# A change to a kernel

A Trainium2 kernel in raw Bass. Each change is traced through the code before it is run; then its result is given, and at the end why.

## The inputs

From the reference program:

~~~python
D_MODEL = 1024
BATCH = 1
SEQ = 1024
DEPTH = 1
DEC_BATCH = 8
DEC_SEQ = 4
PAST_LEN = 8192
PAGE_SIZE = 128
CONV_WIDTH = D_MODEL
CONV_K = 3
GDN_HEADS = 8
GDN_DK = 128
GDN_DV = 128
GDN_CONV_K = 4
GDN_CHUNK = 64
GDN_QK = GDN_HEADS * GDN_DK
GDN_V = GDN_HEADS * GDN_DV
GDN_CONV_CH = 2 * GDN_QK + GDN_V
MEM_TOKENS = 256
MEM_HEADS = 4
MEM_HEAD_DIM = D_MODEL // MEM_HEADS
MEM_Q = MEM_HEADS * MEM_HEAD_DIM
PEER_HEADS = 8
PEER_N_KEYS = 128
PEER_N_EXPERTS = PEER_N_KEYS * PEER_N_KEYS
PEER_D_KEY = 256
PEER_D_HALF = PEER_D_KEY // 2
PEER_TOPK = 16
PEER_BLOCK = 256
N_BRANCHES = 3
EPS = 1e-6
SPLITS = (CONV_WIDTH, CONV_WIDTH, CONV_WIDTH,
          GDN_QK, GDN_QK, GDN_V, GDN_V, GDN_HEADS, GDN_HEADS,
          MEM_Q, N_BRANCHES * D_MODEL)
IN_COLS = 3 * CONV_WIDTH + 2 * GDN_QK + 2 * GDN_V + 2 * GDN_HEADS + MEM_Q + N_BRANCHES * D_MODEL
kernel_name = 'hybrid_conv_gdn_mem_peer_step'
~~~

The reference program's inputs, by name, type and shape:

~~~text
x_prompt: float32 [1, 1024, 1024]
x_sample: float32 [8, 4, 1024]
mem_prompt: float32 [1, 256, 1024]
cache_mem_k: float32 [1, 8, 256, 4, 256]
cache_mem_v: float32 [1, 8, 256, 4, 256]
state_conv: float32 [1, 8, 2, 1024]
state_gdn_conv: float32 [1, 8, 3, 3072]
state_gdn: float32 [1, 8, 8, 128, 128]
norm_mix_g: float32 [1, 1024]
w_in: float32 [1, 1024, 11280]
conv_w: float32 [1, 3, 1024]
gdn_conv_w: float32 [1, 4, 3072]
gdn_a_log: float32 [1, 8]
gdn_dt_bias: float32 [1, 8]
gdn_norm_g: float32 [1, 128]
mem_norm_g: float32 [1, 1024]
w_mem_kv: float32 [1, 1024, 2048]
w_br_conv: float32 [1, 1024, 1024]
w_br_gdn: float32 [1, 1024, 1024]
w_br_mem: float32 [1, 1024, 1024]
w_out: float32 [1, 1024, 1024]
norm_ffn_g: float32 [1, 1024]
peer_w_q: float32 [1, 1024, 2048]
peer_sub_keys: float32 [1, 2, 8, 128, 128]
peer_u: float32 [1, 16384, 1024]
peer_v: float32 [1, 16384, 1024]
final_norm_g: float32 [1024]
~~~

## The kernel

This version passes the check below. Parts that the changes do not touch are left out, as marked.

~~~python
from contextlib import ExitStack
import concourse.bass as bass
from concourse import mybir
P = 128
F32 = mybir.dt.float32
F32R = mybir.dt.float32r
I32 = mybir.dt.int32
U32 = mybir.dt.uint32
ALU = mybir.AluOpType
ACT = mybir.ActivationFunctionType
X = mybir.AxisListType.X
ds = bass.ds
D = 1024
KT = D // P
# ... lines 15 to 17 left out
N = TP + NS
NCH = 3
CH = N // NCH
NT = 9
# ... lines 22 to 26 left out
TOPK = 16
# ... lines 28 to 35 left out
MIX, FFN, FINAL, MEM = range(4)
# ... lines 37 to 40 left out
def chunk(c):
    return slice(c * CH, (c + 1) * CH)
# ... lines 43 to 46 left out
        ps = ctx.enter_context(nc.psum_tensor("ps_const", [P, 2, 512], F32))
# ... lines 48 to 112 left out
def turn_rows(nc, k, rows_dram, xT, n_tiles, name, save=None):
    total = rows_dram.shape[0]
    with ExitStack() as ctx:
        rows = ctx.enter_context(nc.sbuf_tensor(name + "_rows", [P, 2, D], F32))
        ps = ctx.enter_context(nc.psum_tensor(name + "_ps", [P, 2, 2, 512], F32))
        landed = [nc.alloc_semaphore(f"{name}_landed{s}") for s in range(2)]
# ... lines 119 to 152 left out
def norm_channels(nc, k, xT, gain, width, name, high=None, low=None, out=None, wt=None, first_tiles=()):
# ... lines 154 to 156 left out
        sq = ctx.enter_context(nc.sbuf_tensor(name + "_sq", [P, 2, width], F32))
        root = ctx.enter_context(nc.sbuf_tensor(name + "_root", [P, width], F32))
        rinv = ctx.enter_context(nc.sbuf_tensor(name + "_rinv", [P, width], F32))
        full = out if out is not None else ctx.enter_context(nc.sbuf_tensor(name + "_full", [P, 2, width], F32))
        ps = ctx.enter_context(nc.psum_tensor(name + "_ps", [P, nch, 512], F32))
        squared = nc.alloc_semaphore(name + "_squared")
        summed = nc.alloc_semaphore(name + "_summed")
        rooted = nc.alloc_semaphore(name + "_rooted")
        inverted = nc.alloc_semaphore(name + "_inverted")
        normed = nc.alloc_semaphore(name + "_normed")
        high_made = nc.alloc_semaphore(name + "_high")
        low_made = nc.alloc_semaphore(name + "_low")
# ... lines 169 to 219 left out
        def sem(n):
            return nc.alloc_semaphore(f"{name}_{n}")
# ... lines 222 to 225 left out
        self.landed = [sem("landed0"), sem("landed1")]
        self.high_made = sem("high_made")
        self.low_made = sem("low_made")
        self.product_done = sem("product_done")
        self.passed = sem("passed")
    def allocate(self, nc, ctx, name):
        self.raw = ctx.enter_context(nc.sbuf_tensor(name + "_raw", [P, 2, KT, P], F32))
        self.high = [ctx.enter_context(nc.sbuf_tensor(f"{name}_high{s}", [P, KT, P], F32R)) for s in range(2)]
        self.low = [ctx.enter_context(nc.sbuf_tensor(f"{name}_low{s}", [P, KT, P], F32R)) for s in range(2)]
def load_weights(sp, wt, dram, column, w, s, first=False):
    if not first:
        sp.wait_ge(wt.low_made, w - 1)
    sp.dma_start(wt.raw[:, s, :, :], dram[:, ds(column, P)].rearrange("(k p) c -> p k c", p=P)).then_inc(wt.landed[s], 16)
def pass_waits(eng, passed):
    eng.sem_inc(passed, 1)
def cut_weights(pool, wt, s, turn, w, first=False):
    pool.wait_ge(wt.landed[s], 16 * turn + 16)
    if not first:
        pool.wait_ge(wt.product_done, w - 1)
        pass_waits(pool, wt.passed)
    pool.tensor_copy(wt.high[s][:, :, :], wt.raw[:, s, :, :]).then_inc(wt.high_made, 1)
    pool.wait_ge(wt.high_made, w + 1)
    pool.tensor_tensor(wt.low[s][:, :, :], wt.raw[:, s, :, :], wt.high[s][:, :, :].bitcast(F32),
                       ALU.subtract).then_inc(wt.low_made, 1)
def multiply(pe, wt, high, low, banks, s, rows=P, cut=None):
    for n in range(NCH):
        for kk in range(KT):
            if cut and n == 0:
                pe.wait_ge(cut[0], cut[1] + kk + 1)
            for a, b in ((wt.high[s], high), (wt.high[s], low), (wt.low[s], high)):
                last = pe.matmul(banks[0:rows, n, 0:CH], a[:, kk, 0:rows], b[:, kk, chunk(n)],
                                 start=(kk == 0 and a is wt.high[s] and b is high),
                                 stop=(kk == KT - 1 and a is wt.low[s]))
        if n == NCH - 1:
            last.then_inc(wt.product_done, 1)
class Steps:
    def __init__(self, eng, sem, base=0):
        self.eng, self.sem, self.base, self.n = eng, sem, base, 0
# ... lines 264 to 275 left out
    for name, tiles, _ in RUNS:
# ... lines 277 to 281 left out
        def sb(name, shape, dt=F32):
            return ctx.enter_context(nc.sbuf_tensor(name, shape, dt))
        def sem(name):
            return nc.alloc_semaphore(name)
        ps = ctx.enter_context(nc.psum_tensor("p_in", [P, 2, 4, 512], F32))
# ... lines 287 to 522 left out
        def sem(name):
            return nc.alloc_semaphore(name)
# ... lines 525 to 527 left out
        ps = ctx.enter_context(nc.psum_tensor("kv_ps", [P, 4, 512], F32))
        landed = [sem(f"kv_landed{s}") for s in range(4)]
        product_done, kept, turned, rows_kept, out_done = (sem("kv_" + n) for n in ("product", "kept", "turned", "rows", "out"))
# ... lines 531 to 581 left out
        def sb(name, shape, dt=F32):
            return ctx.enter_context(nc.sbuf_tensor(name, shape, dt))
        def sem(name):
            return nc.alloc_semaphore("ap_" + name)
        q = sb("ap_q", [P, 2, KT, P])
        probs = sb("ap_probs", [P, 2, MH, M])
        top, bias, total, inv = (sb("ap_" + n, [P, 2, MH]) for n in ("top", "bias", "total", "inv"))
# ... lines 589 to 593 left out
        landed = [sem("landed0"), sem("landed1")]
        stored = [sem("stored0"), sem("stored1")]
        scored, topped, biased, raised, own, normed, turned, kept, summed, out_kept = (
            sem(n) for n in ("scored", "topped", "biased", "raised", "own", "normed", "turned", "kept", "summed", "out_kept"))
# ... lines 598 to 708 left out
        def sb(name, shape, dt=F32):
            return ctx.enter_context(nc.sbuf_tensor(name, shape, dt))
        def sem(name):
            return nc.alloc_semaphore("as_" + name)
# ... lines 713 to 716 left out
        top, bias, total, inv = (sb("as_" + n, [P, 1]) for n in ("top", "bias", "total", "inv"))
# ... lines 718 to 722 left out
        q_in, zeroed, padded, turned, kept, kept_act, scored, summed, out_kept, stored = (
            sem(n) for n in ("q_in", "zeroed", "padded", "turned", "kept", "kept_act", "scored", "summed", "out_kept", "stored"))
# ... lines 725 to 817 left out
def decay_sums(nc, k):
    with ExitStack() as ctx:
        def sem(name):
            return nc.alloc_semaphore("sums_" + name)
        ps = ctx.enter_context(nc.psum_tensor("sums_ps", [P, 3, NT * H], F32))
        summed, masked, done = sem("summed"), sem("masked"), sem("done")
# ... lines 824 to 850 left out
def delta_prompt(nc, k, io, tmp, S_seq, S_seq_in):
    chunks = TP // P
    NL = len(LEVELS)
    with ExitStack() as ctx:
        def sb(name, dt=F32):
            return [ctx.enter_context(nc.sbuf_tensor(f"dp_{name}{g}", [P, HG, P], dt)) for g in range(2)]
        def sem(name):
            return nc.alloc_semaphore("dp_" + name)
        qkv = ctx.enter_context(nc.sbuf_tensor("dp_qkv", [P, 2, 3, H, P], F32))
# ... lines 860 to 870 left out
        banks = ctx.enter_context(nc.psum_tensor("dp_ps", [P, 2, 4, HG, P], F32))
        landed = [sem("landed0"), sem("landed1")]
# ... lines 873 to 899 left out
            def store(i, s):
                t = 2 * i + s
                for g in range(2):
                    sp.wait_ge(m["y_ready"], 2 * t + g + 1)
                    sp.dma_start(tmp["yb"][:, g * HG:(g + 1) * HG, ds(t * P, P)], y[:, g, :, :]).then_inc(stored[g], 16)
# ... lines 905 to 1026 left out
        def _(act):
            def B(g, b):
                return banks[:, g, b, :, :]
            def square(i, s):
                act.wait_ge(landed[s], 32 * i + 32)
                for g in range(2):
                    act.activation(sq_q[g][:, :, :], q_of(g, s), ACT.Square)
                    act.activation(sq_k[g][:, :, :], k_of(g, s), ACT.Square).then_inc(m["squared"], 1)
            def root(n, g, summed, rooted, out):
# ... lines 1036 to 1097 left out
                    own.did(pool.tensor_tensor(weight[g][:, :, :], over_heads(k["after"][:, :]), over_columns(beta), ALU.mult))
# ... lines 1099 to 1118 left out
        def _(dve):
# ... lines 1120 to 1150 left out
            def chunk_turn(i, s, kind=None):
# ... lines 1152 to 1172 left out
                for lv in range(1, NL):
                    for g in range(2):
                        n = 2 * t + g
                        dve.wait_ge(m["grown"], level_at(t, lv - 1, g, NL - 1))
                        if lv < NL - 1:
                            at = blocks_of(inv[g], lv, 0)
                            dve.tensor_tensor(at, at, packed(B(g, 0), lv), ALU.subtract)
                        at = blocks_of(invT[g], lv, 1)
# ... lines 1181 to 1225 left out
def delta_samples(nc, k, io, tmp, S, S_in):
    levels = [s for s in LEVELS if s < TS]
    last_tile = NT - 1
    with ExitStack() as ctx:
        def sb(name, shape, dt=F32):
            return ctx.enter_context(nc.sbuf_tensor("ds_" + name, shape, dt))
        def sem(name):
            return nc.alloc_semaphore("ds_" + name)
        qkv = sb("qkv", [P, 3, H, NS])
        z = sb("z", [P, H, NS])
        upto, after = sb("upto", [NS, NS]), sb("after", [NS, NS])
        sq, root, rinv = sb("sq", [P, 2, H, NS]), sb("root", [P, 2, H, NS]), sb("rinv", [P, 2, H, NS])
# ... lines 1238 to 1253 left out
        ps = ctx.enter_context(nc.psum_tensor("ds_ps", [P, 8, 512], F32))
        landed, made, did_pe, did_act, stored, S_step = (
            sem(n) for n in ("landed", "dve_step", "pe_step", "act_step", "stored", "S_step"))
# ... lines 1257 to 1260 left out
        def cols(b, rows=P, n=NS):
            return ps[0:rows, b, 0:H * n].rearrange("p (h n) -> p h n", n=n)
        def wide(b, rows=NS):
# ... lines 1264 to 1290 left out
        def _(dve):
            own = Steps(dve, made)
            own.did(dve.tensor_tensor(upto[:, :], k["upto"][0:NS, 0:NS], k["same_seq"][:, :], ALU.mult))
            own.did(dve.tensor_tensor(after[:, :], k["after"][0:NS, 0:NS], k["same_seq"][:, :], ALU.mult))
# ... lines 1295 to 1349 left out
            for h in range(H):
# ... lines 1351 to 1355 left out
                for half in range(2):
                    bs = slice(half * NB // 2, (half + 1) * NB // 2)
                    src = ps[:, 2 * (h % 2) + half, :].rearrange("p (b e) -> p b e", e=P)
                    dve.tensor_tensor(S[:, bs, h, :], S[:, bs, h, :], src, ALU.add).then_inc(S_step, 1)
        @block.scalar
        def _(act):
            act.wait_ge(landed, 32)
            act.activation(sq[:, :, :, :], qkv[:, 0:2, :, :], ACT.Square).then_inc(did_act, 1)
            act.wait_ge(did_pe, 1)
            act.activation(root[:, :, :, :], ps[:, 0, :].rearrange("p (a h n) -> p a h n", a=2, h=H), ACT.Sqrt, bias=k["eps"][:, 0:1]).then_inc(did_act, 1)
# ... lines 1366 to 1371 left out
            act.copy(o_raw[:, :, :], ps[NS:2 * NS, 4:6, :].rearrange("p b (h n) -> p (b h) n", n=P)).then_inc(o_copied, 1)
# ... lines 1373 to 1377 left out
            act.activation(o_root[:, :], o_ss[:, :], ACT.Sqrt, bias=k["eps"][0:NS, 0:1], scale=1.0 / P).then_inc(did_act, 1)
        @block.tensor
        def _(pe):
# ... lines 1381 to 1397 left out
            own.did(pe.matmul(ps[:, 6, 0:NB * H], k["ones"][0:NS, :], g_seq[:, :, :], start=True, stop=True))
# ... lines 1399 to 1419 left out
                                     wq[:, h, b, :, :].rearrange("p a n -> p (a n)"), S[:, b, h, :],
                                     start=(b == 0), stop=(b == NB - 1))
            own.did(last)
            pe.wait_ge(made, 16)
            own.did(heads(wide(2), attnT, v_new))
            pe.wait_ge(made, 20)
            own.did(turn(cols(6), o, NS))
            for h in range(H):
                pe.wait_ge(v_masked, h + 1)
                if h >= 2:
                    pe.wait_ge(S_step, 2 * (h - 2) + 2)
                for half in range(2):
# ... lines 1432 to 1439 stand in the diff
        def sem(name):
            return nc.alloc_semaphore("mb_" + name)
        ps = ctx.enter_context(nc.psum_tensor("mb_ps", [P, 2, 4, 512], F32))
# ... lines 1443 to 1506 stand in the diff
                with act.Fori(1 if st == 0 else 0, KT // 2) as i:
                    for s in range(2):
# ... lines 1509 to 1544 stand in the diff
STASHED = ROUTE_TILES + SPREAD_TILES
TOP_A, TOP_B = 4, 4
assert (TOP_A + 1) * (TOP_B + 1) > TOPK
WIDE = TOP_A * TOPK
PAIRS = WIDE + (TOPK - TOP_A) * TOP_B
class Acts:
    def __init__(self, nc, ctx):
        def sb(name, shape, dt=F32):
            return ctx.enter_context(nc.sbuf_tensor("ea_" + name, shape, dt))
        def sem(name):
            return nc.alloc_semaphore("ea_" + name)
        self.u_raw = sb("u_raw", [P, 2, D])
# ... lines 1557 to 1560 left out
        self.banks = ctx.enter_context(nc.psum_tensor("ea_banks", [P, NCH, 512], F32))
# ... lines 1562 to 1565 left out
def load_u(eng, acts, io, e, s):
    eng.dma_start(acts.u_raw[:, s, :], io["peer_u"][ds(e * P, P), :]).then_inc(acts.u_in[s], 16)
def turn_u(pe, k, acts, half, s, first=False):
# ... lines 1569 to 1573 left out
        last = pe.transpose(acts.ps_t[:, c // 4, c % 4, :], acts.u_raw[:, s, c * P:(c + 1) * P], k["ident"][:, :])
    last.then_inc(acts.u_turned, 1)
def act_chunk(pe, acts, high, low, e, s, n, q):
# ... lines 1577 to 1585 left out
def raise_u(act, acts, io, e, s, before, more=True):
# ... lines 1587 to 1592 left out
        last = act.copy(acts.uT_high[s][:, 4 * b:4 * b + 4, :], acts.ps_t[:, b, :, :])
    last.then_inc(acts.uT_high_made, 1)
def gelu_chunk(act, acts, tmp, half, s, n, q, first=False):
# ... lines 1596 to 1598 left out
    act.activation(acts.coef[:, s, chunk(n)], acts.banks[:, n, 0:CH], ACT.Gelu).then_inc(acts.chunk_kept, 1)
    if n == NCH - 1:
        act.wait_ge(acts.chunk_kept, q + 1)
        act.dma_start(tmp["acts"][ds(2 * half + s, 1), :, :].rearrange("o p n -> p (o n)"), acts.coef[:, s, :]).then_inc(acts.stored[s], 16)
# ... lines 1603 to 1605 left out
        last = dve.tensor_tensor(acts.uT_low[s][:, 4 * b:4 * b + 4, :], acts.ps_t[:, b, :, :],
                                 acts.uT_high[s][:, 4 * b:4 * b + 4, :].bitcast(F32), ALU.subtract)
# ... lines 1608 to 1610 left out
def top_experts(nc, k, io, tmp, high, low, room, picks, wt, acts):
# ... lines 1612 to 1614 left out
    with ExitStack() as ctx:
        def sb(name, shape, dt=F32):
            return ctx.enter_context(nc.sbuf_tensor("tk_" + name, shape, dt))
        def sem(name):
            return nc.alloc_semaphore("tk_" + name)
        ps = ctx.enter_context(nc.psum_tensor("tk_ps", [P, 3, 512], F32))
# ... lines 1621 to 1626 left out
        rows = free[:, 3 * NT * P:6 * NT * P].rearrange("q (t n c) -> q t n c", t=NT, n=3)
        cand = free[:, 6 * NT * P:6 * NT * P + NT * PAIRS].rearrange("q (t c) -> q t c", t=NT)
        top = [sb(f"top{s}", [P, NT, TOPK]) for s in range(2)]
        at = [sb(f"at{s}", [P, NT, TOPK], U32) for s in range(2)]
# ... lines 1631 to 1664 left out
        def cut_queries(pool, i, u):
            w = 2 * i + u
            pool.wait_ge(wt.landed[u], 16 * i + 16)
            pool.wait_ge(acts.chunk_done, 12 * i + 6 * u - 9)
            pass_waits(pool, wt.passed)
            pool.tensor_copy(wt.high[u][:, :, :], wt.raw[:, u, :, :]).then_inc(wt.high_made, 1)
            pool.wait_ge(wt.high_made, w + 1)
            pool.tensor_tensor(wt.low[u][:, :, :], wt.raw[:, u, :, :], wt.high[u][:, :, :].bitcast(F32),
                               ALU.subtract).then_inc(wt.low_made, 1)
# ... lines 1674 to 1928 left out
GATE_BLOCK = 48
def spread_gates(nc, k, io, tmp, high, low, room, picks, wt, acts):
    UN = 4
    BT = GATE_BLOCK
    blocks = N // BT
    units = 2 * BT // UN
    per_tile = units // 4
    SLOTS = 3
    with ExitStack() as ctx:
        def sb(name, shape, dt=F32):
            return ctx.enter_context(nc.sbuf_tensor("sg_" + name, shape, dt))
        def sem(name):
            return nc.alloc_semaphore("sg_" + name)
# ... lines 1942 to 1948 left out
        ps = ctx.enter_context(nc.psum_tensor("sg_ps", [P, SLOTS, UN, P], F32))
        cut, now_made, hot_made, spread, kept = (sem(n) for n in ("cut", "now_made", "hot_made", "spread", "kept"))
# ... lines 1951 to 1987 left out
            def unit(i, r, first=False):
                s = r % SLOTS
                pe.wait_ge(hot_made, units * i + r + 1)
                if not (first and r < SLOTS):
                    pe.wait_ge(kept, units * i + r - (SLOTS - 1))
                for u in range(UN):
                    pe.matmul(ps[:, s, u, :], second_key[s][:, u, :], first_high[s][:, u, :], start=True, stop=False)
                    last = pe.matmul(ps[:, s, u, :], second_key[s][:, u, :], first_low[s][:, u, :], start=False, stop=True)
                last.then_inc(spread, 1)
# ... lines 1997 to 2041 left out
def stashed_values(nc, io, tmp, yT):
    groups = STASHED // 2
    units = KT * NCH
    BANKS = 8
    with ExitStack() as ctx:
        def sb(name, shape, dt=F32):
            return ctx.enter_context(nc.sbuf_tensor("sv_" + name, shape, dt))
        def sem(name):
            return nc.alloc_semaphore("sv_" + name)
        v_raw = sb("v_raw", [P, 2, 2, D])
        coef = sb("coef", [P, 2, 2, N])
        gate = sb("gate", [P, 2, N // GATE_BLOCK, 2, GATE_BLOCK])
# ... lines 2054 to 2080 left out
        def _(pool):
            def turn(i, a):
# ... lines 2083 to 2085 left out
                for s in range(2):
                    at = coef[:, a, s, :].rearrange("p (b n) -> p b n", n=GATE_BLOCK)
# ... lines 2088 to 2133 left out
        def _(dve):
            def cut(i, a):
                g = 2 * i + a
                for s in range(2):
                    dve.wait_ge(c_high_made, 2 * g + s + 1)
                    dve.tensor_tensor(c_low[a][s][:, :], coef[:, a, s, :], c_high[a][s][:, :].bitcast(F32), ALU.subtract).then_inc(c_low_made, 1)
            def sum_up(i, a):
                g = 2 * i + a
                for q in range(units):
                    c, n = q // NCH, q % NCH
                    dve.wait_ge(multiplied, g * units + q + 1)
                    at = yT[:, c, chunk(n)]
# ... lines 2146 to 2155 left out
def experts(nc, k, io, tmp, h_high, h_low, yT):
    tiles = NE // P - STASHED
    groups = tiles // 2
    with ExitStack() as ctx:
        def sb(name, shape, dt=F32):
            return ctx.enter_context(nc.sbuf_tensor("ex_" + name, shape, dt))
        def sem(name):
            return nc.alloc_semaphore("ex_" + name)
# ... lines 2164 to 2168 left out
        gate = sb("gate", [P, 2, N])
# ... lines 2170 to 2178 left out
        units = KT * NCH
# ... lines 2180 to 2303 left out
        def _(dve):
# ... lines 2305 to 2311 left out
            def weigh(g, a, s):
                e = 2 * g + s
                dve.wait_ge(m["gelu_done"], e + 1)
                dve.wait_ge(g_in[s], 16 * g + 16)
                dve.tensor_tensor(coef[:, :], coef[:, :], gate[:, s, :], ALU.mult).then_inc(m["weighted"], 1)
                dve.wait_ge(m["weighted"], e + 1)
                dve.tensor_copy(c_high[a][s][:, :], coef[:, :]).then_inc(m["coef_high"], 1)
                dve.wait_ge(m["coef_high"], e + 1)
                dve.tensor_tensor(c_low[a][s][:, :], coef[:, :], c_high[a][s][:, :].bitcast(F32), ALU.subtract).then_inc(m["coef_low"], 1)
# ... lines 2321 to 2324 left out
            def sum_up(g):
                for c in range(KT):
                    for n in range(NCH):
                        dve.wait_ge(m["multiplied"], g * units + c * NCH + n + 1)
                        at = yT[:, c, chunk(n)]
# ... lines 2330 to 2352 left out
def norm_rows_out(nc, k, yT, gain_dram, dram):
    with ExitStack() as ctx:
        def sb(name, shape):
            return ctx.enter_context(nc.sbuf_tensor("ro_" + name, shape, F32))
        def sem(name):
            return nc.alloc_semaphore("ro_" + name)
        SLOTS = 3
        gain = sb("gain", [P, D])
        sq = sb("sq", [P, 3, N])
        total = sb("total", [1, NT * P])
        root, rinv = sb("root", [P, NT]), sb("rinv", [P, NT])
        rows = sb("rows", [P, SLOTS, D])
# ... lines 2365 to 2367 left out
        gain_in, squared, summed, row_kept, in_columns, rooted, inverted, turned, scaled = (
            sem(n) for n in ("gain_in", "squared", "summed", "row_kept", "in_columns", "rooted", "inverted", "turned", "scaled"))
# ... lines 2370 to 2373 left out
        def _(pe):
# ... lines 2375 to 2381 left out
            for c in range(KT):
                pe.wait_ge(squared, c + 1)
# ... lines 2384 to 2386 left out
                last.then_inc(summed, 1)
            turn(0)
            pe.wait_ge(row_kept, 1 + NCH)
# ... lines 2390 to 2395 left out
        def _(act):
            for c in range(KT):
                if c >= 3:
                    act.wait_ge(summed, c - 2)
                act.activation(sq[:, c % 3, :], yT[:, c, :], ACT.Square).then_inc(squared, 1)
            act.wait_ge(in_columns, 1)
            act.activation(root[:, :], sums[:, :], ACT.Sqrt, bias=k["eps"][:, 0:1], scale=1.0 / D).then_inc(rooted, 1)
        @block.vector
        def _(dve):
            dve.memset(total[:, N:NT * P], 0.0).then_inc(row_kept, 1)
            dve.wait_ge(summed, KT)
            for n in range(NCH):
                dve.tensor_copy(total[:, chunk(n)], row_sums[0:1, n, 0:CH]).then_inc(row_kept, 1)
            dve.wait_ge(rooted, 1)
            dve.reciprocal(rinv[:, :], root[:, :]).then_inc(inverted, 1)
            dve.wait_ge(inverted, 1)
# ... lines 2412 to 2421 left out
        def _(sp):
            sp.dma_start(gain[:, :], gain_dram.rearrange("o d -> (o d)").partition_broadcast(P)).then_inc(gain_in, 16)
            for t in range(NT):
                sp.wait_ge(scaled, t + 1)
                sp.dma_start(dram[t * P:t * P + size[t], :], rows[0:size[t], t % SLOTS, :]).then_inc(stored[t % SLOTS], 16)
            for s in range(SLOTS):
                sp.wait_ge(stored[s], 16 * len(range(s, NT, SLOTS)))
SHAPES = dict(
# ... lines 2430 to 2433 left out
    w_br_conv=(D, D), w_br_gdn=(D, D), w_br_mem=(D, D), w_out=(D, D), norm_ffn_g=(1, D),
    peer_w_q=(D, 2 * D), peer_sub_keys=(2, H, P, P), peer_u=(NE, D), peer_v=(NE, D), final_norm_g=(1, D))
# ... lines 2436 to 2439 left out
def build(nc, io):
    tmp = {name: nc.dram_tensor("tmp_" + name, shape, F32, kind="Internal").ap()
           for name, shape in dict(
               xT=(P, KT, N), ya=(P, KT, N), qkv=(P, 3 * KT, N), z=(P, KT, N), mq=(P, KT, N), gate=(P, 3 * KT, N),
               ym=(P, KT, N), yb=(P, KT, N), x2T=(P, KT, N), gates=(N // GATE_BLOCK, P, P, GATE_BLOCK),
               acts=(STASHED, P, N)).items()}
    with ExitStack() as ctx:
        def sb(name, shape, dt=F32):
            return ctx.enter_context(nc.sbuf_tensor(name, shape, dt))
# ... lines 2449 to 2453 left out
        def gain(n):
            return k["chan_a"][:, :, A_GAIN + n:A_GAIN + n + 1]
        with nc.cleanup_on_exit(), ExitStack() as part:
            k["chan_g"] = part.enter_context(nc.sbuf_tensor("chan_g", [P, 3 * KT, 32], F32))
            make_constants(nc, k, io)
            high = part.enter_context(nc.sbuf_tensor("h_high", [P, KT, N], F32R))
            low = part.enter_context(nc.sbuf_tensor("h_low", [P, KT, N], F32R))
            wt = Weights(nc, part, "w_in")
            with nc.sbuf_tensor("xT", [P, KT, N], F32) as xT:
                turn_rows(nc, k, io["x"], xT, NT, "x", save=tmp["xT"])
                norm_channels(nc, k, xT, gain(MIX), N, "mix", high=high, low=low, wt=wt,
                              first_tiles=[(io["w_in"], run_column("conv", 0, u)) for u in range(2)])
            project_in(nc, k, io, tmp, high, low, wt)
        with nc.cleanup_on_exit(), ExitStack() as part:
            memT, memn, kT = (part.enter_context(nc.sbuf_tensor(n, [P, KT, M], F32)) for n in ("memT", "memn", "kT"))
            v_rows = part.enter_context(nc.sbuf_tensor("v_rows", [P, MT, D], F32))
            turn_rows(nc, k, io["mem"], memT, MT, "mem")
            norm_channels(nc, k, memT, gain(MEM), M, "memn", out=memn)
            memory_kv(nc, k, io, memn, kT, v_rows)
            cache = part.enter_context(nc.sbuf_tensor("cache", [P, NB, MT, D], F32))
            cache_in = [nc.alloc_semaphore(f"cache_in{b}") for b in range(NB)]
            attend_prompt(nc, k, io, tmp, kT, v_rows, cache, cache_in)
            attend_samples(nc, k, io, tmp, cache, cache_in)
        with nc.cleanup_on_exit(), ExitStack() as part:
            for name, shape in (("decays", [P, 3, NT, H]), ("beta_decay", [P, NT, H]), ("level", [P, len(LEVELS), P])):
                k[name] = part.enter_context(nc.sbuf_tensor(name, shape, F32))
            S_seq = part.enter_context(nc.sbuf_tensor("S_seq", [P, NB, H, P], F32))
            decay_sums(nc, k)
            S_seq_in = nc.alloc_semaphore("S_seq_in")
            delta_prompt(nc, k, io, tmp, S_seq, S_seq_in)
            delta_samples(nc, k, io, tmp, S_seq, S_seq_in)
        with nc.cleanup_on_exit(), nc.sbuf_tensor("yT", [P, KT, N], F32) as yT:
            with ExitStack() as part:
# ... lines 2487 to 2498 stand in the diff
                with nc.cleanup_on_exit():
                    experts(nc, k, io, tmp, high, low, yT)
            with nc.cleanup_on_exit():
                stashed_values(nc, io, tmp, yT)
            norm_rows_out(nc, k, yT, io["final_norm_g"], io["out_y"])
def kernel(**inputs):
    import numpy as _np
    import concourse.bacc as _bacc
    from concourse.bass_utils import run_bass_kernel_spmd as _run
    nc = _bacc.Bacc("TRN2", target_bir_lowering=False, num_devices=1)
    tokens = [_np.reshape(inputs[name], (-1, D)) for name in ("x_prompt", "x_sample")]
# ... lines 2510 to 2518 left out
    return (r["out_y"][:TP].reshape(1, TP, D), r["out_y"][TP:].reshape(NB, TS, D),
            r["out_mem_k"].reshape(1, 1, M, MH, D // MH), r["out_mem_v"].reshape(1, 1, M, MH, D // MH),
            r["out_conv_p"].reshape(1, 1, CK - 1, D), r["out_gconv_p"].reshape(1, 1, GK - 1, 3 * D),
            r["out_gdn_p"].reshape(1, 1, H, P, P), r["out_conv_s"].reshape(1, NB, CK - 1, D),
            r["out_gconv_s"].reshape(1, NB, GK - 1, 3 * D), r["out_gdn_s"].reshape(1, NB, H, P, P))
~~~

## The check

Each version is built for the chip and then run in the instruction-level simulator with its race detector on. The run must end, and the outputs must be finite and agree with the reference within bounds. A version can fail by a data race, a semaphore race, a deadlock, NaN or inf, wrong values, a read of memory that it has not written, or a refusal by the build. The simulator fills memory that was never written with NaN and refuses most reads of bytes that still belong to an earlier tile.

## Change 1, to the kernel above

~~~diff
--- before.py
+++ after.py
@@ -1432,8 +1432,23 @@
                     bs = slice(half * NB // 2, (half + 1) * NB // 2)
                     last = pe.matmul(ps[:, 2 * (h % 2) + half, :], k_out[:, h, :], v_seq[:, h % 2, bs, :], start=True, stop=True)
                 last.then_inc(grow_done, 1)
-def merge_branches(nc, k, io, tmp, x2T, high, low, wt):
-    stages = (("ya", "w_br_conv"), ("yb", "w_br_gdn"), ("ym", "w_br_mem"), (None, "w_out"))
+def multiply_by_rows(pe, wt, high, low, banks, s, cut=None, row_done=None):
+    for kk in range(KT):
+        if cut:
+            pe.wait_ge(cut[0], cut[1] + kk + 1)
+        for n in range(NCH):
+            for a, b in ((wt.high[s], high), (wt.high[s], low), (wt.low[s], high)):
+                last = pe.matmul(banks[:, n, 0:CH], a[:, kk, :], b[:, kk, chunk(n)],
+                                 start=(kk == 0 and a is wt.high[s] and b is high),
+                                 stop=(kk == KT - 1 and a is wt.low[s]))
+        if kk == KT - 1:
+            last.then_inc(wt.product_done, 1)
+        elif row_done:
+            last.then_inc(row_done, 1)
+def merge_branches(nc, k, io, tmp, x2T, high, low, wt, wt_next, gain):
+    stages = (("ya", "w_br_conv"), ("yb", "w_br_gdn"), ("ym", "w_br_mem"))
+    W0 = 3 * KT
+    units = NCH * KT
     with ExitStack() as ctx:
         def sb(name, shape, dt=F32):
             return ctx.enter_context(nc.sbuf_tensor("mb_" + name, shape, dt))
@@ -1443,64 +1458,153 @@
         raw = sb("raw", [P, KT, N])
         gate = sb("gate", [P, 2, N])
         part = sb("part", [P, 2, N])
+        w_high = wt.high + [sb("w_high", [P, KT, P], F32R)]
+        w_low = wt.low + [sb("w_low", [P, KT, P], F32R)]
         merged = x2T
+        root, rinv = gate[:, 0, chunk(0)], gate[:, 0, chunk(1)]
+        sq = [gate[:, 1, chunk(n)] for n in range(NCH)]
+        full = [part[:, j // NCH, chunk(j % NCH)] for j in range(2 * NCH)]
+        first_in = [sem(f"first_in{kk}") for kk in range(KT)]
         raw_in = sem("raw_in")
         gate_in = [sem("gate_in0"), sem("gate_in1")]
-        high_made, low_made, gated, merged_done = sem("high_made"), sem("low_made"), sem("gated"), sem("merged_done")
-        x2_out = sem("x2_out")
+        high_made, low_made, row_done, gated, merged_done, last_merged = (
+            sem(n) for n in ("high_made", "low_made", "row_done", "gated", "merged_done", "last_merged"))
+        weighed = sem("weighed")
+        squared, summed, rooted, inverted, normed, h_high_made, h_low_made, x2_out = (
+            sem(n) for n in ("squared", "summed", "rooted", "inverted", "normed", "h_high_made", "h_low_made", "x2_out"))
         block = ctx.enter_context(nc.Block())
+        def unit(u):
+            return u // KT, u % KT, W0 + u
         @block.sync
         def _(sp):
-            sp.dma_start(raw[:, :, :], tmp["ya"]).then_inc(raw_in, 16)
+            def next_raw(st, c):
+                sp.wait_ge(low_made, KT * st + c + 1)
+                src = tmp[stages[st + 1][0]] if st < 2 else tmp["xT"]
+                sp.dma_start(raw[:, ds(c, 1), :], src[:, ds(c, 1), :]).then_inc(raw_in, 16)
+            for u in range(2):
+                load_weights(sp, wt, io[stages[0][1]], u * P, u, u, first=True)
+            for kk in range(KT):
+                sp.dma_start(raw[:, kk, :], tmp["ya"][:, kk, :]).then_inc(first_in[kk], 16)
             for st, (_, name) in enumerate(stages):
                 if st == 0:
-                    for u in range(2):
-                        load_weights(sp, wt, io[name], u * P, u, u, first=True)
+                    for c in range(2):
+                        next_raw(0, c)
                 with sp.Fori(1 if st == 0 else 0, KT // 2) as i:
                     for u in range(2):
                         load_weights(sp, wt, io[name], (2 * i + u) * P, st * KT + 2 * i + u, u)
-                if st < 3:
-                    sp.wait_ge(low_made, KT * (st + 1))
-                    sp.dma_start(raw[:, :, :], tmp[stages[st + 1][0]] if st < 2 else tmp["xT"]).then_inc(raw_in, 16)
-            sp.wait_ge(gated, 4 * KT)
-            sp.dma_start(tmp["x2T"], x2T[:, :, :]).then_inc(x2_out, 16)
-            sp.wait_ge(x2_out, 16)
+                        next_raw(st, 2 * i + u)
+            def store(n):
+                sp.wait_ge(gated, W0 + KT * (n + 1))
+                sp.dma_start(tmp["x2T"][:, :, chunk(n)], x2T[:, :, chunk(n)]).then_inc(x2_out, 16)
+            for u in range(units):
+                n, c, w = unit(u)
+                load_weights(sp, wt, io["w_out"], c * P, w, u % 2)
+                if n and c == KT - 1:
+                    store(n - 1)
+            for u in range(2):
+                sp.wait_ge(wt.low_made, W0 + units - 1 + u)
+                load_weights(sp, wt_next, io["peer_w_q"], u * P, u, u, first=True)
+            store(NCH - 1)
+            sp.wait_ge(x2_out, 16 * NCH)
         @block.gpsimd
         def _(pool):
             for u in range(2):
                 cut_weights(pool, wt, u, 0, u, first=True)
-            with pool.Fori(1, 4 * KT // 2) as i:
+            with pool.Fori(1, W0 // 2 + 1) as i:
                 for u in range(2):
                     cut_weights(pool, wt, u, i, 2 * i + u)
+            for u in range(2, units):
+                _, _, w = unit(u)
+                pool.wait_ge(wt.high_made, w + 1)
+                pool.tensor_tensor(w_low[u % 3][:, :, :], wt.raw[:, u % 2, :, :], w_high[u % 3][:, :, :].bitcast(F32),
+                                   ALU.subtract).then_inc(wt.low_made, 1)
+            for u in range(2):
+                pool.wait_ge(wt.product_done, W0 + units - 2 + u)
+                cut_weights(pool, wt_next, u, 0, u, first=True)
         @block.tensor
         def _(pe):
-            for st in range(4):
+            def branch(st):
                 for s in range(2):
                     w = st * KT + s
                     pe.wait_ge(wt.low_made, w + 1)
                     if st:
                         pe.wait_ge(gated, w - 1)
-                    multiply(pe, wt, high, low, ps[:, s, :, :], s, cut=(low_made, KT * st) if s == 0 else None)
-                with pe.Fori(1, KT // 2) as i:
+                    if s == 0:
+                        multiply_by_rows(pe, wt, high, low, ps[:, s, :, :], s, cut=(low_made, KT * st))
+                    else:
+                        multiply(pe, wt, high, low, ps[:, s, :, :], s)
+                with pe.Fori(1, KT // 2 - 1) as i:
                     for s in range(2):
                         w = st * KT + 2 * i + s
                         pe.wait_ge(wt.low_made, w + 1)
                         pe.wait_ge(gated, w - 1)
                         multiply(pe, wt, high, low, ps[:, s, :, :], s)
+                for s in range(2):
+                    w = st * KT + KT - 2 + s
+                    pe.wait_ge(wt.low_made, w + 1)
+                    pe.wait_ge(gated, w - 1)
+                    if s:
+                        multiply_by_rows(pe, wt, high, low, ps[:, s, :, :], s, row_done=row_done)
+                    else:
+                        multiply(pe, wt, high, low, ps[:, s, :, :], s)
+            def rows(u, kks, cut=False):
+                n, c, w = unit(u)
+                for kk in kks:
+                    if cut:
+                        pe.wait_ge(low_made, W0 + kk + 1)
+                    for a, b in ((w_high[u % 3], high), (w_high[u % 3], low), (w_low[u % 3], high)):
+                        last = pe.matmul(ps[:, u % 2, n, 0:CH], a[:, kk, :], b[:, kk, chunk(n)],
+                                         start=(kk == 0 and a is w_high[u % 3] and b is high),
+                                         stop=(kk == KT - 1 and a is w_low[u % 3]))
+                if KT - 1 in kks:
+                    last.then_inc(wt.product_done, 1)
+            def add_squares(u):
+                n, c, w = unit(u)
+                pe.wait_ge(squared, u + 1)
+                if c == 0 and n >= 2:
+                    pe.wait_ge(rooted, n - 1)
+                pe.matmul(ps[:, n % 2, 3, 0:CH], k["ones"][:, :], sq[u % 3], start=(c == 0), stop=(c == KT - 1)).then_inc(summed, 1)
+            for st in range(3):
+                branch(st)
+            for u in range(2):
+                pe.wait_ge(wt.low_made, W0 + u + 1)
+                pe.wait_ge(gated, W0 + u - 1)
+                rows(u, range(KT - 1), cut=True)
+            for u in range(2):
+                rows(u, [KT - 1], cut=True)
+            for u in range(2, units):
+                n, c, w = unit(u)
+                pe.wait_ge(wt.low_made, w + 1)
+                pe.wait_ge(gated, w - 1)
+                if c == 0:
+                    pe.wait_ge(low_made, W0 + KT + n)
+                rows(u, range(KT))
+                add_squares(u - 2)
+            for u in range(units - 2, units):
+                add_squares(u)
         @block.scalar
         def _(act):
-            for st in range(4):
-                for c in range(KT):
-                    if c == 0:
-                        if st < 3:
-                            act.wait_ge(raw_in, 16 * (st + 1))
+            def cut(st):
+                for kk in range(KT):
+                    if st == 0:
+                        act.wait_ge(first_in[kk], 16)
+                    else:
+                        act.wait_ge(raw_in, 16 * KT * st)
+                        if kk < KT - 1:
+                            act.wait_ge(row_done, (KT - 1) * (st - 1) + kk + 1)
                         else:
-                            act.wait_ge(merged_done, 2 * KT)
-                        if st:
-                            act.wait_ge(wt.product_done, st * KT)
-                    act.copy(high[:, c, :], raw[:, c, :] if st < 3 else merged[:, c, :]).then_inc(high_made, 1)
-                if st == 3:
-                    break
+                            act.wait_ge(wt.product_done, KT * st)
+                    act.copy(high[:, kk, :], raw[:, kk, :]).then_inc(high_made, 1)
+            def cut_merged():
+                for kk in range(KT - 1):
+                    act.wait_ge(row_done, 2 * (KT - 1) + kk + 1)
+                    act.wait_ge(merged_done, KT + kk + 1)
+                    act.copy(high[:, kk, :], merged[:, kk, :]).then_inc(high_made, 1)
+                act.wait_ge(wt.product_done, W0)
+                for n in range(NCH):
+                    act.wait_ge(last_merged, n + 1)
+                    act.copy(high[:, KT - 1, chunk(n)], merged[:, KT - 1, chunk(n)]).then_inc(high_made, 1)
+            def load_gates(st):
                 if st == 0:
                     for s in range(2):
                         act.dma_start(gate[:, s, :], tmp["gate"][:, s, :]).then_inc(gate_in[s], 16)
@@ -1509,36 +1613,124 @@
                         w = st * KT + 2 * i + s
                         act.wait_ge(gated, w - 1)
                         act.dma_start(gate[:, s:s + 1, :], tmp["gate"][:, ds(w, 1), :]).then_inc(gate_in[s], 16)
+            def raise_weights(u):
+                _, _, w = unit(u)
+                act.wait_ge(wt.landed[u % 2], 16 * (w // 2) + 16)
+                act.wait_ge(wt.product_done, w - 2)
+                act.copy(w_high[u % 3][:, :, :], wt.raw[:, u % 2, :, :]).then_inc(wt.high_made, 1)
+            def square(u):
+                n, c, w = unit(u)
+                act.wait_ge(gated, w + 1)
+                if u >= 3:
+                    act.wait_ge(summed, u - 2)
+                act.activation(sq[u % 3], x2T[:, c, chunk(n)], ACT.Square).then_inc(squared, 1)
+            def find_root(n):
+                act.wait_ge(summed, KT * (n + 1))
+                if n:
+                    act.wait_ge(inverted, n)
+                act.activation(root, ps[:, n % 2, 3, 0:CH], ACT.Sqrt, bias=k["eps"][:, 0:1], scale=1.0 / D).then_inc(rooted, 1)
+            def raise_h(n, cs):
+                for c in cs:
+                    act.wait_ge(normed, KT * n + c + 1)
+                    act.copy(high[:, c, chunk(n)], full[c % 6]).then_inc(h_high_made, 1)
+            for st in range(3):
+                cut(st)
+                load_gates(st)
+            cut_merged()
+            raise_weights(2)
+            for u in range(units):
+                n, c, w = unit(u)
+                if 1 <= u < units - 2:
+                    raise_weights(u + 2)
+                if n and c == 2:
+                    find_root(n - 1)
+                square(u)
+                if n and 3 <= c < 7:
+                    raise_h(n - 1, (2 * c - 6, 2 * c - 5))
+            find_root(NCH - 1)
+            raise_h(NCH - 1, range(KT))
         @block.vector
         def _(dve):
-            for st in range(4):
-                for c in range(KT):
-                    dve.wait_ge(high_made, st * KT + c + 1)
-                    src = raw[:, c, :] if st < 3 else merged[:, c, :]
-                    dve.tensor_tensor(low[:, c, :], src, high[:, c, :].bitcast(F32), ALU.subtract).then_inc(low_made, 1)
-                if st == 3:
-                    dve.wait_ge(raw_in, 64)
-                    dve.wait_ge(low_made, 4 * KT)
-                with dve.Fori(0, KT // 2) as i:
+            def cut(st, kks):
+                for kk in kks:
+                    dve.wait_ge(high_made, st * KT + kk + 1)
+                    src = raw[:, kk, :] if st < 3 else merged[:, kk, :]
+                    dve.tensor_tensor(low[:, kk, :], src, high[:, kk, :].bitcast(F32), ALU.subtract).then_inc(low_made, 1)
+            def weigh(st, i, s):
+                c = 2 * i + s
+                w = st * KT + c
+                dve.wait_ge(wt.product_done, w + 1)
+                dve.wait_ge(gate_in[s], 16 * (st * (KT // 2)) + 16 * i + 16)
+                for n in range(NCH):
+                    at = merged[:, ds(c, 1), chunk(n)].rearrange("p o n -> p (o n)") if st == 0 else part[:, s, chunk(n)]
+                    last = dve.tensor_tensor(at, ps[:, s, n, 0:CH], gate[:, s, chunk(n)], ALU.mult)
+                last.then_inc(gated, 1)
+                if st:
+                    dve.wait_ge(gated, w + 1)
+                    dve.tensor_tensor(merged[:, ds(c, 1), :], merged[:, ds(c, 1), :], part[:, s:s + 1, :], ALU.add).then_inc(merged_done, 1)
+            def weigh_last():
+                w = W0 - 1
+                dve.wait_ge(wt.product_done, w + 1)
+                dve.wait_ge(gate_in[1], 16 * (W0 // 2))
+                for n in range(NCH):
+                    dve.tensor_tensor(part[:, 1, chunk(n)], ps[:, 1, n, 0:CH], gate[:, 1, chunk(n)], ALU.mult).then_inc(weighed, 1)
+                    dve.wait_ge(weighed, n + 1)
+                    at = merged[:, KT - 1, chunk(n)]
+                    dve.tensor_tensor(at, at, part[:, 1, chunk(n)], ALU.add).then_inc(last_merged, 1)
+                dve.wait_ge(weighed, NCH)
+                dve.sem_inc(gated, 1)
+            def invert(n):
+                dve.wait_ge(rooted, n + 1)
+                if n:
+                    dve.wait_ge(normed, KT * n)
+                dve.reciprocal(rinv, root).then_inc(inverted, 1)
+                dve.wait_ge(inverted, n + 1)
+            def scale(n, cs):
+                for c in cs:
+                    j = KT * n + c
+                    if j >= 6:
+                        dve.wait_ge(h_low_made, KT * n + c - 5 if c >= 6 else KT * n)
+                    dve.scalar_tensor_tensor(out=full[c % 6], in0=x2T[:, c, chunk(n)], scalar=gain[:, c, :], in1=rinv,
+                                             op0=ALU.mult, op1=ALU.mult).then_inc(normed, 1)
+            def cut_h(n, cs):
+                for c in cs:
+                    dve.wait_ge(h_high_made, KT * n + c + 1)
+                    dve.tensor_tensor(low[:, c, chunk(n)], full[c % 6], high[:, c, chunk(n)].bitcast(F32), ALU.subtract).then_inc(h_low_made, 1)
+            cut(0, range(KT))
+            for st in range(3):
+                with dve.Fori(0, KT // 2 - 1) as i:
                     for s in range(2):
-                        c = 2 * i + s
-                        w = st * KT + c
-                        dve.wait_ge(wt.product_done, w + 1)
-                        if st < 3:
-                            dve.wait_ge(gate_in[s], 16 * (st * (KT // 2)) + 16 * i + 16)
-                        for n in range(NCH):
-                            at = merged[:, ds(c, 1), chunk(n)].rearrange("p o n -> p (o n)")
-                            if st == 0:
-                                last = dve.tensor_tensor(at, ps[:, s, n, 0:CH], gate[:, s, chunk(n)], ALU.mult)
-                            elif st < 3:
-                                last = dve.tensor_tensor(part[:, s, chunk(n)], ps[:, s, n, 0:CH], gate[:, s, chunk(n)], ALU.mult)
-                            else:
-                                x_at = raw[:, ds(c, 1), chunk(n)].rearrange("p o n -> p (o n)")
-                                last = dve.tensor_tensor(at, ps[:, s, n, 0:CH], x_at, ALU.add)
-                        last.then_inc(gated, 1)
-                        if st in (1, 2):
-                            dve.wait_ge(gated, w + 1)
-                            dve.tensor_tensor(merged[:, ds(c, 1), :], merged[:, ds(c, 1), :], part[:, s:s + 1, :], ALU.add).then_inc(merged_done, 1)
+                        weigh(st, i, s)
+                weigh(st, KT // 2 - 1, 0)
+                if st < 2:
+                    cut(st + 1, range(KT))
+                    weigh(st, KT // 2 - 1, 1)
+                else:
+                    cut(3, range(KT - 1))
+                    weigh_last()
+            for n in range(NCH):
+                dve.wait_ge(high_made, W0 + KT + n)
+                c = KT - 1
+                dve.tensor_tensor(low[:, c, chunk(n)], merged[:, c, chunk(n)], high[:, c, chunk(n)].bitcast(F32), ALU.subtract).then_inc(low_made, 1)
+            dve.wait_ge(raw_in, 16 * KT * 3)
+            dve.wait_ge(low_made, W0 + KT + 2)
+            for u in range(units):
+                n, c, w = unit(u)
+                dve.wait_ge(wt.product_done, w + 1)
+                dve.tensor_tensor(x2T[:, c, chunk(n)], ps[:, u % 2, n, 0:CH], raw[:, c, chunk(n)], ALU.add).then_inc(gated, 1)
+                if n:
+                    if c == 2:
+                        invert(n - 1)
+                    if 4 <= c:
+                        cut_h(n - 1, (2 * c - 8, 2 * c - 7))
+                    if 3 <= c < 7:
+                        scale(n - 1, (2 * c - 6, 2 * c - 5))
+            n = NCH - 1
+            invert(n)
+            scale(n, range(6))
+            cut_h(n, range(2))
+            scale(n, range(6, KT))
+            cut_h(n, range(2, KT))
 LOWEST = -3.4028234663852886e38
 ROUTE_TILES = 2 * H + 4
 SPREAD_TILES = 44
@@ -2487,12 +2679,10 @@
                 high = part.enter_context(nc.sbuf_tensor("h2_high", [P, KT, N], F32R))
                 low = part.enter_context(nc.sbuf_tensor("h2_low", [P, KT, N], F32R))
                 with nc.cleanup_on_exit(), ExitStack() as streams:
-                    picks = streams.enter_context(nc.sbuf_tensor("picks", [P, 2 * NT * TOPK * TOPK], F32))
                     wt_merge = Weights(nc, streams, "w_mb")
                     wt_keys = Weights(nc, streams, "w_tk", slots_of=wt_merge)
-                    merge_branches(nc, k, io, tmp, yT, high, low, wt_merge)
-                    norm_channels(nc, k, yT, gain(FFN), N, "ffn", high=high, low=low, wt=wt_keys,
-                                  first_tiles=[(io["peer_w_q"], u * P) for u in range(2)])
+                    merge_branches(nc, k, io, tmp, yT, high, low, wt_merge, wt_keys, gain(FFN))
+                    picks = streams.enter_context(nc.sbuf_tensor("picks", [P, 2 * NT * TOPK * TOPK], F32))
                     acts = Acts(nc, streams)
                     top_experts(nc, k, io, tmp, high, low, yT, picks, wt_keys, acts)
                     spread_gates(nc, k, io, tmp, high, low, yT, picks, wt_merge, acts)
~~~

### Trace

1. The diff, in order.
 - `multiply_by_rows` is added: kk outside, n inside, three banks, optional `row_done`.
 - `merge_branches` gains `wt_next` and `gain`. A third pair `w_high[2]`, `w_low[2]` is allocated; `sq`, `root`, `rinv`, `full` become views of `gate` and `part`.
 - sync: per-row `raw` loads, `next_raw`, 24 `w_out` loads, `store(n)`, `wt_next` loads.
 - gpsimd: the Fori now covers w = 2..25, then only low halves for u = 2..23, then `wt_next`.
 - tensor: branches, then 24 units chunk by chunk, and `add_squares` into `ps[:, n % 2, 3]`.
 - scalar: row cuts, `raise_weights`, squares, roots, `raise_h`.
 - vector: cuts, `weigh_last`, `invert`, `scale`, `cut_h`.
 - `build`: `norm_channels` is dropped for "ffn"; `picks` is allocated later.

2. Row loads: can `raw[:, c]` be overwritten while it is read? `next_raw(st, c)` waits `low_made >= 8*st + c + 1`, so DVE's subtract of row c is done, and ScalarE's copy before it. `raw_in` gets 8*16 = 128 per stage. `cut(1)` waits 128, `cut(2)` 256, and the residual add 384. The DMAs of stage 2 need `low_made >= 9`, which itself needs the 128, so no later transfer can fill the count. Closed by the totals.

3. Does `cut(st)` overwrite `high` under PE? For st = 1, kk = 0 it waits `row_done >= 1`, row 0 of unit 7; kk = 7 waits `product_done >= 8`. Matmuls complete in program order, so unit 6 is finished too. For st = 3, kk = 6: `row_done >= 14 + 7 = 21`, and PE makes 3*7 = 21. `merged_done` reaches 8 + 7 = 15, and `8 + 6 + 1 = 15` is asked. Counts agree.

4. Is there a cycle around `cut(1, range(KT))`, which DVE runs before weighing unit 7? It needs `product_done >= 8`; unit 7 needs `gated >= 6`. Unit 8 needs `gated >= 7`, given by unit 6. Unit 9 needs 8, given after the cut. sync's `next_raw(1, 0)` stands between the loads of w = 8 and w = 9, and needs unit 7's first row, `raw_in` at 128, ScalarE's copy and DVE. No cycle.

5. Stage-3 counts. `high_made`: 24 + 7 = 31, then 32, 33, 34 for row 7 by chunks. DVE waits `32 + n`. `low_made` goes 32, 33, 34; PE's `rows(u, [7], cut=True)` waits 32, u = 8 waits 33, u = 16 waits 34. `gated` reaches 24 through `dve.sem_inc(gated, 1)` behind `weighed >= 3`. Unit 0 waits 23 and writes bank `ps[:, 0, 0]`, while `weigh_last` reads `ps[:, 1, *]`; unit 1 waits 24. Disjoint banks.

6. Sums: n = 0 and 2 share `ps[:, 0, 3]`. u = 16's `add_squares` waits `rooted >= 1`; n = 1 uses `ps[:, 1, 3]`. The Trainium skill says a first matmul clears bits only in its own bank, so the interleaved product groups are safe.

7. Act/PE cycle at u = 10: `find_root(0)` needs `summed >= 8`, made by `add_squares(7)` after `rows(9)`. `raise_weights(9)` stood at u = 7, and `raise_weights(12)` needs `product_done >= 34`, which is u = 9. No cycle. `full` has six slots: c = 6 waits `h_low_made >= 8n + 1`, and `cut_h` of 0 and 1 came at c = 4. For the final chunk, `scale(range(6))`, `cut_h(range(2))`, then 6 and 7: it runs.

8. Weight slots. For u = 3 (w = 27), `w_high[0]` was last read by u = 0 (w = 24); `product_done >= 25` covers it. `wt_next` slot 0 was last read by u = 21 (w = 45); the wait is 46. Slot 1 by u = 22; the wait is 47. The raw slots wait `low_made` 47 and 48. All covered.

9. `wt.high_made` now has two writers. Pool increments it for w = 0..25 (`pool.Fori(1, W0 // 2 + 1)` runs i = 1..12), then ScalarE for w = 26 on. Pool's w = 25 does the copy, then `pool.wait_ge(wt.high_made, w + 1)`, that is 26, then the subtract that reads `wt.high[1]`. ScalarE's `raise_weights(2)` is w = 26. Can its increment arrive before Pool's w = 25 copy has incremented?

10. The waits of `raise_weights(2)`:
 - `landed[0] >= 16*13 + 16 = 224`. sync issued that load after `wt.low_made >= w - 1 = 25`, meaning w = 0..24 only.
 - `product_done >= 24`. That is the same condition Pool's w = 25 copy waits for, so neither follows the other.
 - Program order after `cut_merged`: `row_done`, `merged_done`, `product_done >= 24`, `last_merged >= 3`. Those come from PE's units up to 23 and from DVE's `weigh` and `weigh_last`. PE has waited only `wt.low_made >= 24` by then for unit 23; DVE does not wait on weights.
 PE's `wt.low_made >= 26` for unit 1 is PE's first point that follows Pool's w = 25, and nothing in ScalarE's chain before `raise_weights(2)` depends on it.

11. Values on that schedule: Pool has finished w = 24, so `high_made` = 25. ScalarE's copy of w = 26 may give 26 while Pool's w = 25 copy still runs; Pool's wait for 26 is then met by ScalarE, and the subtract may read an unfinished `wt.high[1]`. On the ordinary timing ScalarE is held by `weigh_last` and Pool is first, so the values would probably be right, but the two increments are not ordered.

12. Is the same true of u = 3? `raise_weights(3)` stands after `square(0)`, which waits `gated >= 25`, hence unit 0's product. PE issues `rows(0, [7])` after unit 1's wait on `wt.low_made >= 26`, so Pool's w = 25 is finished. Only the handover at w = 25/26 is open.

13. `picks` moves after `merge_branches`; its 18432 bytes are no longer live there, against 8192 bytes of new weights, so space is eased. `scalar_tensor_tensor` takes SBUF operands throughout.

14. Weighing: slot reuse, banks, row counts and progress all close. The one thing found is the unordered pair of increments on `wt.high_made` at 26, which a checker that follows ordering sees on any timing. The forecast is a semaphore race, with some doubt whether the detector judges by order or by what the run did.

Verdict before the run: it fails with a semaphore race (chance of passing: 23 in 100).

### Result

The version failed with a semaphore race.

~~~text
SemaphoreRace: Activation (I-10094) increments semaphore 102:w_mb_high_made from 26 to 27 and is not ordered after Pool (I-7764)'s wait for it >= 26, which can be met by Pool (I-7760) (incremented it to 26) and also by this update: on hardware the wait may pass after either.
~~~

## Trying a fix

Steps 9 to 11 found it: Activation's 26 to 27 on w_mb_high_made is `raise_weights(2)`; Pool's wait for 26 is `cut_weights` at w = 25. ScalarE must first see w = 25's low half, `wt.low_made` at 26; only this handover changes the incrementing engine.

~~~diff
--- before.py
+++ after.py
@@ -1638,4 +1638,5 @@
                 load_gates(st)
             cut_merged()
+            act.wait_ge(wt.low_made, W0 + 2)
             raise_weights(2)
             for u in range(units):
~~~

The 26th `wt.low_made` increment is Pool's w = 25 subtract, behind its wait for 26, so ScalarE's copy follows that wait. Pool's w = 25 needs loads and `product_done >= 24`, nothing from `raise_weights(2)`, so no cycle arises. Later high halves are all ScalarE's, in order. The remaining risk is a second fault in the long new schedule, or in left-out code that relies on the weights' semaphores; the printed counts close. Chance of passing: 80 in 100.

The patched version passed the check.

The pass confirms that ordering ScalarE's first increment behind Pool's w = 25 closes the race; no chip ran it. It cures the fault, but gives up any overlap of ScalarE's w = 26 copy with Pool's w = 25 subtract. A ScalarE wait for `wt.high_made` at 26 in the same place would also satisfy the rule, since it orders the increment after the 26 that Pool's wait counts; that form was not run. "Later high halves are all ScalarE's" holds for `wt` alone: `cut_weights(pool, wt_next, u, 0, u, first=True)` makes two on Pool.

## Why change 1 failed

An increment that a wait for at least a count does not count, but that could meet it in place of one it counts, must be ordered after that wait, or after the increments the wait counted; this settled rule for semaphores decides the case. Before the change Pool alone raised `wt.high_made` here, so its program order gave both.

Whether data would suffer on a chip is unclear: copy and subtract share partitions, while the stale read that the Trainium skill's GPSIMD page describes is of partitions written by a different core.

The trace in hindsight. The forecast was right. Steps 9 and 10 decided it and hold: the shared count, and the finding that ScalarE's waits do not follow Pool's w = 25. The result settles the doubt in step 14: each engine's increment arrived in the harmless order and the version was still rejected, so the check judges by ordering. Step 12's claim that only the 25/26 handover is open agrees with the patched version, which adds one wait there and nothing else. Step 11's possible read of an unfinished `wt.high[1]` remains open for a chip. Step 8 takes it from the name `slots_of` that `wt_next` shares the slots of `wt`, as that code is left out; the deciding steps rest on printed lines.

To carry over. When a change lets a second engine continue a semaphore's count, check at the handover that, for every wait which does not count its first increment, that increment is ordered after the wait or after the increments which the wait counts, not merely likely to come later.
